# A change to a kernel

A Trainium2 kernel in Tile. Each change is traced through the code before it is run; then its result is given, and at the end why.

## The inputs

From the reference program:

~~~python
D_MODEL = 1024
BATCH = 1
SEQ = 1024
DEPTH = 2
A_WIDTH = D_MODEL // 2
A_GROUPS = 4
A_GROUP_DIM = A_WIDTH // A_GROUPS
CHUNK = 128
B_WIDTH = D_MODEL // 2
POOL_WINDOWS = (2, 4, 8, 16)
B_GROUP_DIM = B_WIDTH // len(POOL_WINDOWS)
HEAD_DIM = 64
C_HEADS = (3 * D_MODEL) // (8 * HEAD_DIM)
C_WIDTH = C_HEADS * 2 * HEAD_DIM
D_PATTERNS = ((128, 1), (512, 4), (2048, 16))
D_HEADS_PER_GROUP = D_MODEL // (4 * HEAD_DIM)
D_HEADS = D_HEADS_PER_GROUP * len(D_PATTERNS)
D_QKV_WIDTH = D_HEADS * HEAD_DIM
D_OUT_WIDTH = D_HEADS_PER_GROUP * HEAD_DIM
Q_BLOCK = 128
ROPE_THETA = 500000.0
ROPE_DIM = HEAD_DIM // 4
D_FF = 2816
CONV_WIDTH = 3
EPS = 1e-6
MAX_POS_OFFSET = 1024
kernel_name = "hybrid_gmlp_pool_diffattn_dilated_block"
~~~

The reference program's inputs, by name, type and shape:

~~~text
x: float32 [1, 1024, 1024]
positions: int32 [1, 1024]
norm_mix: float32 [2, 1024]
norm_ffn: float32 [2, 1024]
final_norm: float32 [1024]
even_w_in: float32 [1, 1024, 1536]
gmlp_v_gain: float32 [1, 512]
gmlp_w_s: float32 [1, 4, 128, 128]
gmlp_b_s: float32 [1, 4, 128]
pool_w: float32 [1, 4, 128, 128]
pool_scale: float32 [1, 512]
even_w_out: float32 [1, 1024, 1024]
odd_w_in: float32 [1, 1024, 4608]
lambda_q1: float32 [1, 64]
lambda_k1: float32 [1, 64]
lambda_q2: float32 [1, 64]
lambda_k2: float32 [1, 64]
subln_gain: float32 [1, 128]
odd_w_out: float32 [1, 1024, 1024]
ffn_w_up: float32 [2, 1024, 5632]
ffn_conv_w: float32 [2, 3, 1, 2816]
ffn_conv_b: float32 [2, 2816]
ffn_w_down: float32 [2, 2816, 1024]
~~~

## The kernel

This version passes the check below. Parts that the changes do not touch are left out, as marked.

~~~python
import functools
import math
from contextlib import ExitStack
import concourse.bass as bass
import concourse.tile as tile
from concourse import mybir
from concourse.masks import make_identity
from concourse._compat import with_exitstack
F32 = mybir.dt.float32
F32R = mybir.dt.float32r
I32 = mybir.dt.int32
AF = mybir.ActivationFunctionType
ALU = mybir.AluOpType
PSUM = bass.MemoryType.PSUM
DRAM = bass.MemoryType.DRAM
P = 128
D = 1024
S = 1024
KT = D // P
HF = 512
FF = 2816
NFF = FF // P
CHUNKS = (2, 4, 4, 4, 4, 4)
EPS = 1e-6
NEG = -1.0e30
LAMBDA_INIT = 0.8 - 0.6 * math.exp(-0.3)
ROPE_THETA = 500000.0
WINDOWS = (2, 4, 8, 16)
QK_C = (0, 1, 2, 3, 4, 5)
QK_D = (6, 7, 8, 9, 10, 11)
V_C = (12, 13, 14)
V_D = (15, 16, 17)
OUT_A = (6, 7, 0, 1, 2, 3)
OUT_B = (4, 5)
PC_MIX = (0, 8)
PC_FFN = (16, 24)
PC_FIN = 32
PC_VG = 40
PC_PS = 44
PC_SUB = 48
PC_CB = (49, 71)
PC_CW = (93, 159)
NPC = 225
CC_INV = 0
CC_SGN = 1
CC_CNT = 2
NCC = 2 + 15
NARROW = (18432 - 16512 - 512) // 4
@with_exitstack
def tile_block(
    ctx: ExitStack,
    tc: tile.TileContext,
    xT,
# ... lines 54 to 64 left out
    w_ooutb,
    w_up,
    w_dn,
    out,
):
    nc = tc.nc
    V, A, G, T = nc.vector, nc.scalar, nc.gpsimd, nc.tensor
    const = ctx.enter_context(tc.tile_pool(name="const", bufs=1))
    dram = ctx.enter_context(tc.tile_pool(name="dram", bufs=1, space=DRAM))
    wraw_p = ctx.enter_context(tc.tile_pool(name="wraw", bufs=2))
    wsp_p = ctx.enter_context(tc.tile_pool(name="wsp", bufs=4))
    hn_p = ctx.enter_context(tc.tile_pool(name="hn", bufs=1))
    ps_mm = ctx.enter_context(tc.tile_pool(name="ps_mm", bufs=2, space=PSUM))
    ident = const.tile([P, P], F32, name="ident")
    make_identity(nc, ident)
    narrow = const.tile([P, NARROW], F32, name="narrow")
# ... lines 81 to 88 left out
    def pcol(c):
        return prm_sb[:, c : c + 1]
    hph, hpl = (
        [[hn_p.tile([P, 2, HF], F32R, name=f"hp{x}_{m}_{h}") for h in range(2)] for m in range(KT // 2)] for x in "hl"
    )
    hnh, hnl = ([[t[k // 2][h][:, k % 2, :] for h in range(2)] for k in range(KT)] for t in (hph, hpl))
    h_dram = dram.tile([KT, P, S], F32, name="h_dram")
    y_dram = dram.tile([KT, P, S], F32, name="y_dram")
    u_dram = dram.tile([S, 3, 4, 66], F32, name="u_dram")
    a_dram = dram.tile([NFF, P, S], F32, name="a_dram")
    def w_tiles():
        return [wsp_p.tile([P, 1024], F32R, tag=f"w{x}", name=f"w{x}") for x in "hl"]
    class Weights:
        def __init__(self, src, ncol=2048):
            self.w = ncol // 2
            self.parts = []
            for i in range(2):
                raw = wraw_p.tile([P, self.w], F32, tag="raw", name="raw")
                nc.sync.dma_start(raw, src[:, i * self.w : (i + 1) * self.w])
                wh, wl = (t[:, : self.w] for t in w_tiles())
                A.copy(wh, raw)
                V.tensor_sub(wl, raw, wh.bitcast(F32))
                self.parts.append((wh, wl))
        def __call__(self, o, n):
            i, o = o // self.w, o % self.w
            return [t[:, o : o + n] for t in self.parts[i]]
    load_w = Weights
    ahead = {}
    def get_w(src, i, key, ncol=2048):
        return ahead.pop((key, i)) if (key, i) in ahead else load_w(src[i], ncol)
    def load_ahead(src, i, key, ncol=2048):
        ahead[key, i] = load_w(src[i], ncol)
    ps_turn = [0]
    def ps_acc(name):
        ps_turn[0] = (ps_turn[0] + 1) % 3
        if ps_turn[0]:
            return ps_mx.tile([P, HF], F32, tag="mx", name=name)
        return ps_mm.tile([P, HF], F32, tag="mm", name=name)
    def mm3(ps, lh, ll, rh, rl, first, last, more=False):
        T.matmul(ps, lh, rh, start=first, stop=False, skip_group_check=more)
        T.matmul(ps, lh, rl, start=False, stop=False, skip_group_check=more)
        T.matmul(ps, ll, rh, start=False, stop=last, skip_group_check=more)
    def proj_T(ps, w, c0, half, ncol=256, kts=None):
        kts = range(KT) if kts is None else kts
        n = len(kts)
        for i, kt in enumerate(kts):
            mm3(ps, *w(i * ncol + c0, P), hnh[kt][half], hnl[kt][half], i == 0, i == n - 1)
    def split(hi, lo, src):
        A.copy(hi, src)
        V.tensor_sub(lo, src, hi.bitcast(F32))
    def rsqrt(pool, y, v, n, wide=P):
        t = pool.tile([P, wide], F32, tag="rs_t", name="rs_t", bufs=1)
        t = t[:, :n]
        V.tensor_scalar(y.bitcast(I32), v.bitcast(I32), 1, None, op0=ALU.logical_shift_right)
        V.tensor_scalar(y.bitcast(I32), y.bitcast(I32), -1, 0x5F3759DF, op0=ALU.mult, op1=ALU.add)
        for _ in range(3):
            V.tensor_tensor(t, y, y, op=ALU.mult)
            V.scalar_tensor_tensor(t, t, -0.5, v, op0=ALU.mult, op1=ALU.mult)
            V.scalar_tensor_tensor(y, t, 1.5, y, op0=ALU.add, op1=ALU.mult)
    class Norm:
        def __init__(self, pool):
            self.pool = pool
            self.sums = {}
        def add(self, c0, kt, src):
            w = src.shape[-1]
            if kt == 0:
                self.sums[c0] = self.pool.tile([P, w], F32, tag="nsum", name="nsum", bufs=2)
                A.activation(self.sums[c0], src, AF.Square)
            else:
                sq = self.pool.tile([P, w], F32, tag="nsq", name="nsq", bufs=2)
                A.activation(sq, src, AF.Square)
                V.tensor_add(self.sums[c0], self.sums[c0], sq)
        def stats(self, c0):
            s = self.sums[c0]
            n = s.shape[-1] // P
            ps = ps_sm.tile([P, HF], F32, tag="sm", name="ps_n")
            for j in range(n):
                T.matmul(ps[:, j : j + 1], s[:, j * P : (j + 1) * P], ones, start=True, stop=True)
            v = self.pool.tile([P, P], F32, tag="n_v", name="n_v", bufs=2)
            y = self.pool.tile([P, P], F32, tag="n_y", name="n_y", bufs=2)
            V.tensor_scalar(v[:, :n], ps[:, :n], 1.0 / D, EPS, op0=ALU.mult, op1=ALU.add)
            rsqrt(self.pool, y[:, :n], v[:, :n], n)
            rb = self.pool.tile([P, n, P], F32, tag="nsq", name="n_rb", bufs=2)
            V.tensor_copy(rb, y[:, :n].unsqueeze(2).to_broadcast([P, n, P]))
            pb = ps_sm.tile([P, HF], F32, tag="sm", name="ps_b")
            for j in range(n):
                T.matmul(pb[:, j * P : (j + 1) * P], rb[:, j, :], ident, start=True, stop=True)
            return pb[:, : n * P], y
        def apply(self, c0, srcs, gcol):
            pb, _ = self.stats(c0)
            w = srcs[0].shape[-1]
            half, o = c0 // HF, c0 % HF
            for kt in range(KT):
                t = self.pool.tile([P, w], F32, tag="nt", name="n_t", bufs=2)
                V.scalar_tensor_tensor(t, srcs[kt], pcol(gcol + kt), pb, op0=ALU.mult, op1=ALU.mult)
                split(hnh[kt][half][:, o : o + w], hnl[kt][half][:, o : o + w], t)
    def rope_tables(cosT, sinT, ang, n, tmp):
        posi = n.bitcast(I32)
        for b in range(4):
            nc.sync.dma_start(posi[b * 32 : b * 32 + 32], pos[b % 2].partition_broadcast(32))
        V.tensor_copy(ang, posi)
        V.tensor_scalar(ang, ang, cst_sb[:, CC_INV : CC_INV + 1], None, op0=ALU.mult)
        magic = 12582912.0
        V.tensor_scalar(n, ang, 1.0 / (2 * math.pi), magic, op0=ALU.mult, op1=ALU.add)
        V.tensor_scalar(n, n, magic, None, op0=ALU.subtract)
        c1 = 6.28125
        c2 = 0.00193500518798828125
        c3 = 2 * math.pi - c1 - c2
        for c in (c1, c2, c3):
            V.scalar_tensor_tensor(ang, n, -c, ang, op0=ALU.mult, op1=ALU.add)
        pif = 3.1415925
        V.tensor_scalar(ang, ang, pif, -pif, op0=ALU.min, op1=ALU.max)
        A.activation(tmp, ang, AF.Abs)
        A.activation(sinT, ang, AF.Sin)
        A.activation(cosT, tmp, AF.Sin, bias=halfpi, scale=-1.0)
        V.tensor_scalar(sinT, sinT, cst_sb[:, CC_SGN : CC_SGN + 1], None, op0=ALU.mult)
    class FFN:
        def __init__(self, layer, stack):
            self.layer = layer
            hp = stack.enter_context(tc.tile_pool(name=f"ffh{layer}", bufs=1, reuse_waits="tile"))
            self.raw_p = stack.enter_context(tc.tile_pool(name=f"ffr{layer}", bufs=4, reuse_waits="tile"))
            self.np = tc.tile_pool(name=f"ffn{layer}", bufs=1, reuse_waits="tile")
            self.tile = lambda x, m, h, t: hp.tile([P, 2, HF], t, tag=f"{x}{m}{h}", name=f"{x}_{m}_{h}")
            self.H = self.blocks("h", F32)
            self.hT = self.rows(self.H)
            self.norm = Norm(self.np.__enter__())
            self.forms = {}
        def blocks(self, x, t):
            return [[self.tile(x, m, h, t) for h in range(2)] for m in range(KT // 2)]
        def rows(self, blocks):
            return [[blocks[k // 2][h][:, k % 2, :] for h in range(2)] for k in range(KT)]
        def add(self, kt, half, ps):
            h = self.hT[kt][half]
            V.tensor_tensor(h, ps, h, op=ALU.add)
            self.norm.add(half * HF, kt, h)
            nc.sync.dma_start(h_dram[kt, :, half * HF : (half + 1) * HF], h)
        def apply(self, half):
            pb, _ = self.norm.stats(half * HF)
            H = self.H
            if half == 0:
                self.X = self.blocks("x", F32R)
            X = self.X
# ... lines 231 to 238 left out
            def scaled(m):
                for kt in (2 * m, 2 * m + 1):
                    t = self.hT[kt][half]
                    V.scalar_tensor_tensor(t, t, pcol(PC_FFN[self.layer] + kt), pb, op0=ALU.mult, op1=ALU.mult)
            def put(name, m, src):
                hi, lo = self.B[name]
                split(hi[m], lo[m], src)
            if half == 0:
                for m in range(4):
                    scaled(m)
                    put("b11" if m < 2 else "b21", m % 2, H[m][0])
                return
            for m in range(2):
                scaled(m)
# ... lines 253 to 263 left out
            self.B["t4"] = [[self.tile("h", m, 1, F32R) for m in ms] for ms in ((0, 1), (2, 3))]
# ... lines 265 to 267 left out
        def raw(self, j):
            f = self.forms[j] = {}
            src = w_up[self.layer, j].rearrange("p (k x c) -> p k x c", x=2, c=P)
            for i, x in enumerate("ag"):
                f[x] = self.raw_p.tile([P, 1024], F32, tag="wr", name="wr")
                nc.sync.dma_start(f[x].rearrange("p (k c) -> p k c", c=P), src[:, :, i, :])
        def hi(self, j, n, src):
            t = self.forms[j][n] = [x[:, : src.shape[-1]] for x in w_tiles()] + [src]
            A.copy(t[0], src)
        def lo(self, j, n):
            h, l, src = self.forms[j][n]
            V.tensor_sub(l, src, h.bitcast(F32))
        def form(self, j, n, part):
            if part == 1:
                return self.lo(j, n)
            if n == 0:
                self.raw(j)
            f = self.forms[j]
            a, g = f["a"], f["g"]
            c0, c1 = slice(0, HF), slice(HF, S)
            if n == 0:
                self.hi(j, 0, a)
            elif n == 1:
                q = f["q"] = wraw_p.tile([P, 1024], F32, tag="raw", name="q")
                V.tensor_add(q[:, c0], g[:, c0], g[:, c1])
                V.tensor_add(q[:, c1], q[:, c0], a[:, c0])
                self.hi(j, 1, q)
            elif n == 2:
                q = f["q"]
                V.tensor_add(q[:, c0], a[:, c0], g[:, c0])
                V.tensor_add(q[:, c1], q[:, c1], a[:, c1])
                self.hi(j, 2, q)
            else:
                self.hi(j, 3, g[:, c1])
        def forms_of(self, j, n):
            self.form(j, n, 0)
            self.form(j, n, 1)
        def ahead(self, i):
            for j in range(2):
                self.forms_of(j, i)
        PRODUCTS = {
# ... lines 309 to 311 left out
        def product(self, j, n):
            st = self.st.setdefault(j, {})
            tile_n, block, b, opens = self.PRODUCTS[n]
            bank = {2: "y", 3: "z", 5: "z"}.get(n, "x")
            if opens:
                st[bank] = ps_mm.tile([P, HF], F32, tag="mm", name="ps_x") if n == 1 else ps_mx.tile(
                    [P, HF], F32, tag="mx", name=f"ps_{bank}")
            wh, wl, _ = self.forms[j][tile_n]
            bh, bl = self.B[b]
            for k in range(4):
                c = slice(block * HF + k * P, block * HF + (k + 1) * P)
                mm3(st[bank], wh[:, c], wl[:, c], bh[k // 2][:, k % 2, :], bl[k // 2][:, k % 2, :], opens and k == 0, k == 3, not opens)
            self.read(j, n, st)
        def read(self, j, n, st):
            ep = self.ep
            def copy(key, bank):
                st[key] = ep.tile([P, HF], F32, tag="sb", name=f"f_{key}", bufs=5)
                A.copy(st[key], st[bank])
            if n == 1:
                copy("x1", "x")
            elif n == 2:
                st["a"] = ep.tile([P, P + S], F32, tag="f_a", name="f_a", bufs=2)
                G.memset(st["a"][:, 0:2], 0.0)
                V.tensor_tensor(st["a"][:, 2 : 2 + HF], st["y"], st["x1"], op=ALU.add)
            elif n == 3:
                copy("z1", "z")
            elif n == 4:
                copy("u2", "x")
            elif n == 5:
                V.tensor_tensor(st["a"][:, 2 + HF : 2 + S], st["z"], st["u2"], op=ALU.add)
            elif n == 6:
                st["g1"] = ep.tile([P, HF], F32, tag="sb", name="f_g1", bufs=5)
                V.tensor_tensor(st["g1"], st["x"], st["z1"], op=ALU.add)
        def conv(self, j):
            st, a = self.st[j], self.st[j]["a"]
            cw = PC_CW[self.layer] + 3 * j
            acc = st["acc"] = self.H[j % 4][0].rearrange("p a b -> p (a b)")
            A.activation(acc, a[:, 2 : 2 + S], AF.Identity, bias=pcol(PC_CB[self.layer] + j), scale=pcol(cw + 2))
            V.scalar_tensor_tensor(acc, a[:, 1 : 1 + S], pcol(cw + 1), acc, op0=ALU.mult, op1=ALU.add)
            V.scalar_tensor_tensor(acc, a[:, 0:S], pcol(cw), acc, op0=ALU.mult, op1=ALU.add)
            A.activation(acc, acc, AF.Gelu_apprx_tanh)
        def gate(self, j):
            st = self.st.pop(j)
            acc = st["acc"]
            V.scalar_tensor_tensor(acc[:, :HF], acc[:, :HF], -1.0, st["x"], op0=ALU.mult, op1=ALU.mult)
            V.scalar_tensor_tensor(acc[:, HF:], acc[:, HF:], -1.0, st["g1"], op0=ALU.mult, op1=ALU.mult)
            nc.sync.dma_start(a_dram[j], acc)
        def up(self):
            self.st = {}
            both = (0, 1)
            for n in (1, 2):
                for j in both:
                    self.product(j, n)
            for j in both:
                self.forms_of(j, 2)
            for n in (3, 4):
                for j in both:
                    self.product(j, n)
            for j in both:
                self.forms_of(j, 3)
            for n in (5, 6):
                for j in both:
                    self.product(j, n)
                    if n == 5:
                        self.conv(j)
                    else:
                        self.forms_of(2, j)
            for j in both:
                self.product(j, 7)
                self.gate(j)
                self.forms_of(2, 2 + j)
            for j in range(2, NFF):
                nxt = j + 1 if j + 1 < NFF else None
                def form(n, part):
                    if nxt is not None:
                        self.form(nxt, n, part)
                self.product(j, 1)
                if j > 2:
                    self.form(j, 3, 1)
                self.product(j, 2)
                if j > 2:
                    self.gate(j - 1)
                form(0, 0)
                if nxt is None:
                    self.fetch(0)
                self.product(j, 4)
                form(0, 1)
                if nxt is None:
                    self.residual(0)
                self.product(j, 3)
                form(1, 0)
                self.product(j, 6)
                form(1, 1)
                if nxt is None:
                    self.residual(1)
                self.product(j, 5)
                form(2, 0)
                if nxt is None:
                    load_ahead(w_dn[self.layer], 0, f"dn{self.layer}")
                    self.fetch(1)
                self.product(j, 7)
                self.conv(j)
                form(2, 1)
                form(3, 0)
            self.gate(NFF - 1)
        FIRST = [sum(CHUNKS[:c]) for c in range(len(CHUNKS))]
        def residual(self, i):
            new = [[self.tile("x", m, h, F32) for h in range(2)] for m in (2 * i, 2 * i + 1)]
            self.xT = (self.xT if i else []) + [[t[:, k, :] for t in pair] for pair in new for k in range(2)]
            for kt in range(4 * i, 4 * i + 4):
                for half in range(2):
                    nc.sync.dma_start(self.xT[kt][half], h_dram[kt, :, half * HF : (half + 1) * HF])
        def fetch(self, c):
            if c >= len(CHUNKS):
                return
            for i in range(CHUNKS[c]):
                raw = self.raw_p.tile([P, 2, HF], F32, tag="wr", name="ar")
                nc.sync.dma_start(raw.rearrange("p a b -> p (a b)"), a_dram[self.FIRST[c] + i])
                split(hph[i][c % 2], hpl[i][c % 2], raw)
        def down(self, c, norm, after, follow):
# ... lines 432 to 434 left out
            ws = {}
            def mm(n, c0, w):
                wi = n * P // ncol
                if wi not in ws:
                    ws[wi] = get_w(w_dn[self.layer], tiles + wi, f"dn{self.layer}")
                ps = ps_acc("ps_d")[:, :w]
                half, o = c0 // HF, c0 % HF
# ... lines 442 to 445 left out
                h = self.xT[n][half][:, o : o + w]
                V.tensor_tensor(h, ps, h, op=ALU.add)
                if last:
                    norm.add(c0, n, h)
            if not last:
                for n in range(KT):
                    for half in range(2):
                        mm(n, half * HF, HF)
                return
            for c0, w in ((0, HF), (HF, HF)) if follow else ((0, HF), (HF, HF // 2), (HF + HF // 2, HF // 2)):
                for n in range(KT):
                    mm(n, c0, w)
                    if c0 == HF and n % 4 == 3 and follow:
                        load_ahead(*follow[n // 4])
                after(norm, c0, [self.xT[k][c0 // HF][:, c0 % HF : c0 % HF + w] for k in range(KT)])
        def run(self, after, follow=()):
            self.np.__exit__(None, None, None)
            with tc.tile_pool(name=f"ffe{self.layer}", bufs=1, reuse_waits="tile") as self.ep:
                self.up()
            with tc.tile_pool(name=f"ffm{self.layer}", bufs=1, reuse_waits="tile") as np_:
                norm = Norm(np_)
                for c in range(len(CHUNKS)):
                    if c > 0:
                        self.fetch(c + 1)
                    self.down(c, norm, after, follow)
    def out_proj(ff):
        for pair in range(2):
            ws = [get_w(w_eout, pair * 2 + i, "eout") for i in range(2)]
            for half in range(2):
                for i in range(2):
                    for n in range(2):
                        kt = (pair * 2 + i) * 2 + n
                        ps = ps_acc("ps_o")
                        proj_T(ps, ws[i], n * P, half)
                        ff.add(kt, half, ps)
                    if pair == 1 and half == 1:
                        ff.ahead(i)
                if pair == 1:
                    ff.apply(half)
    def odd_mixer():
        stack = ExitStack()
        with stack:
            ent = stack.enter_context
            qk_p = ent(tc.tile_pool(name="od_qk", bufs=2))
            st_p = ent(tc.tile_pool(name="od_st", bufs=1))
            op = ent(tc.tile_pool(name="od", bufs=1))
            wk = ent(tc.tile_pool(name="od_wk", bufs=2))
            sm = ent(tc.tile_pool(name="od_sm", bufs=4))
            ps_sc = ent(tc.tile_pool(name="ps_sc", bufs=3, space=PSUM))
            ps_sm = ent(tc.tile_pool(name="ps_s3", bufs=3, space=PSUM))
            cosT = op.tile([P, HF], F32, name="cosT")
            sinT = op.tile([P, HF], F32, name="sinT")
            rope_tables(cosT, sinT, *[wk.tile([P, HF], F32, tag="P", name=f"r_{x}", bufs=3) for x in range(3)])
            zm = op.tile([P, S], F32, name="zm")
# ... lines 500 to 502 left out
            band = op.tile([P, 256], F32, name="band")
# ... lines 504 to 508 left out
            band4 = op.tile([P, 256], F32, name="band4")
            kq = wk.tile([P, 256], I32, tag="sw", name="kq", bufs=2)
            G.iota(kq, pattern=[[1, 256]], base=256, channel_multiplier=-1)
            V.tensor_scalar(kq, kq, 3, None, op0=ALU.bitwise_and)
            V.tensor_copy(band4, kq)
            V.tensor_scalar(band4, band4, 1.0, NEG, op0=ALU.min, op1=ALU.mult)
            G.affine_select(out=band4[:, P:], in_=band4[:, P:], compare_op=ALU.is_ge, fill=NEG, base=0,
                            pattern=[[-1, P]], channel_multiplier=1)
            lb = wk.tile([P, 4, 64], F32, tag="o", name="lb")
            A.dma_start(lb, lams.partition_broadcast(P))
            ld = narrow[:, 266:268]
            lj = wk.tile([P, 2, 64], F32, tag="o", name="lj")
# ... lines 521 to 527 left out
            class Proj:
                def __init__(self, wi, perm):
                    self.perm = perm
                    self.w = get_w(w_oin, wi, "oin")
                    self.raws = [qk_p.tile([P, S], F32, tag=f"qk{c}", name=f"qk{c}") for c in range(2)]
                    self.rp = wk.tile([P, HF], F32, tag="rp", name="rp", bufs=1)
                def rows(self, c, half):
                    b = (c * 2 + half) * 32
                    return self.rp[b : b + 32], self.raws[c][48:80, half * HF : (half + 1) * HF]
                def half(self, half):
                    for c in range(2):
                        ps = ps_mm.tile([P, HF], F32, tag="mm", name="ps_qk")
                        proj_T(ps, self.w, c * P, half)
                        A.copy(self.raws[c][:, half * HF : (half + 1) * HF], ps)
                        nc.sync.dma_start(*self.rows(c, half))
                def rope(self):
                    rp = self.rp
                    sw = wk.tile([P, HF], F32, tag="sw", name="sw", bufs=2)
                    V.stream_shuffle(sw, rp, swap)
                    V.tensor_tensor(sw, sw, sinT, op=ALU.mult)
                    V.tensor_tensor(rp, rp, cosT, op=ALU.mult)
                    V.tensor_add(rp, rp, sw)
                    for c in range(2):
                        for half in range(2):
                            packed, own = self.rows(c, half)
                            nc.sync.dma_start(own, packed)
                def stacks(self):
                    qs = [st_p.tile([P, S], F32R, tag=f"qs{x}", name=f"qs{x}") for x in range(2)]
                    kh = [st_p.tile([P, S], F32R, tag=f"kh{x}", name=f"kh{x}") for x in range(2)]
                    kl = [st_p.tile([P, S], F32R, tag=f"kl{x}", name=f"kl{x}") for x in range(2)]
                    lo, hi = slice(0, 64), slice(64, 128)
                    q, k = self.raws
                    def vw(ap):
                        return ap.rearrange("p (l r) -> p r l", r=4) if self.perm else ap
                    def dst(ap):
                        return ap.rearrange("p (r l) -> p r l", r=4) if self.perm else ap
# ... lines 564 to 571 left out
            class Values:
                def __init__(self, wi, perm):
                    self.perm = perm
                    self.w = get_w(w_oin, wi, "oin")
                    self.v = [wk.tile([P, KT, P], F32, tag="v", name="v", bufs=4) for _ in range(2)]
                    if perm:
                        self.dram = dram.tile([S, 256], F32, tag="v_dram", name="v_dram", bufs=2)
                def half(self, half):
                    for p in range(2):
                        ps = ps_mm.tile([P, 2, 256], F32, tag="mm", name="ps_vv")
# ... lines 582 to 592 left out
                        vt = wk.tile([P, 2, 256], F32, tag="sw", name="vt", bufs=2)
# ... lines 594 to 600 left out
            def scores(sc, qs, kh, kl, qo, ko):
                q, k = qs[:, qo : qo + P], slice(ko, ko + sc.shape[-1])
                T.matmul(sc, q, kh[:, k], start=True, stop=False)
                T.matmul(sc, q, kl[:, k], start=False, stop=True)
            def dilated(g, jj, v, qs, kh, kl):
                perm = g > 0
                late = None
                for blk in range(8):
# ... lines 609 to 620 left out
                    us = sm.tile([P, 2, 66], F32, tag="us", name="us", bufs=4)
                    pt = wk.tile([P, 2, 256], F32, tag="P", name="pt", bufs=3)
                    for x in range(2):
                        sc = ps_sc.tile([P, HF], F32, tag="sc", name="sc_d")
# ... lines 625 to 633 left out
            def apply_d(g, jj, v, pt, us, nb, kb0, rows):
                tr = ps_sm.tile([P, 4, P], F32, tag="sm", name="tr_d")
# ... lines 636 to 638 left out
                at = wk.tile([P, 4, P], F32, tag="aT", name="at_d", bufs=3)
                V.tensor_copy(at[:, : 2 * nb, :], tr[:, : 2 * nb, :])
                av = ps_sm.tile([P, 2, P], F32, tag="sm", name="av_d")
# ... lines 642 to 648 left out
            def combine(t):
                uf = wk.tile([P, 3, 4, 66], F32, tag="P", name="uf", bufs=3)
                nc.sync.dma_start(uf, u_dram[t * P : (t + 1) * P])
                nmx, ssum = uf[:, :, :, 64], uf[:, :, :, 65]
                nm = sm.tile([P, 4], F32, tag="nm", name="nm", bufs=2)
                V.tensor_reduce(out=nm, in_=nmx.rearrange("p g h -> p h g"), op=ALU.min, axis=mybir.AxisListType.X)
                wg = sm.tile([P, 3, 4], F32, tag="wg", name="wg", bufs=2)
# ... lines 656 to 663 left out
                o = wk.tile([P, 4, 64], F32, tag="od", name="od_o", bufs=2)
# ... lines 665 to 667 left out
            def combined(t, o):
                tr = ps_sm.tile([P, 2, P], F32, tag="sm", name="tr_y")
                for x in range(2):
                    T.transpose(tr[:, x, :], o[:, x * 2 : x * 2 + 2, :].rearrange("p a b -> p (a b)"), ident)
                ys = wk.tile([P, 2, P], F32, tag="oj", name="ys", bufs=1)
                A.copy(ys, tr)
                nc.sync.dma_start(y_dram[6:8, :, t * P : (t + 1) * P].rearrange("x p t -> p x t"), ys)
            def differential(c, v, qs, kh, kl):
                late = []
                for half in range(2):
                    o_sb = wk.tile([P, 4, P], F32, tag="o", name="o_sb")
                    ssq = sm.tile([P, 8], F32, tag="ssq", name="ssq", bufs=2)
                    for q in range(4):
# ... lines 681 to 685 left out
                        for x in range(2):
                            pt = wk.tile([P, S], F32, tag="P", name="pt_c", bufs=3)
                            nmx = sm.tile([P, 2], F32, tag="nmx", name="nmx")
                            ssum = sm.tile([P, 1], F32, tag="ssum", name="ssum")
                            for ch in range(nch):
                                sc = ps_sc.tile([P, HF], F32, tag="sc", name="sc_c")
# ... lines 692 to 701 left out
                        cf = sm.tile([P, 1], F32, tag="cf", name="cf", bufs=3)
                        rs1 = sm.tile([P, 1], F32, tag="rs1", name="rs1")
# ... lines 704 to 715 left out
            def apply_c(v, i, a, rs1, o, ssq):
                av = ps_sm.tile([P, P], F32, tag="sm", name="av_c")
                for j0 in range(0, i + 1, 4):
                    n = min(4, i + 1 - j0)
                    tr = ps_sm.tile([P, 4, P], F32, tag="sm", name="tr_c")
                    for k in range(n):
                        T.transpose(tr[:, k, :], a[:, (j0 + k) * P : (j0 + k + 1) * P], ident)
                    at = wk.tile([P, 4, P], F32, tag="aT", name="at_c", bufs=3)
# ... lines 724 to 728 left out
                junk = wk.tile([P, P], F32, tag="oj", name="oj", bufs=1)
                A.activation(junk, av, AF.Square, scale=rs1, accum_out=ssq)
            def finish_c(c, half, o_sb, ssq):
                rst = sm.tile([P, 8], F32, tag="rst", name="rst", bufs=2)
# ... lines 733 to 735 left out
                tr = ps_sm.tile([P, 4, P], F32, tag="sm", name="tr_o")
# ... lines 737 to 739 left out
                y = wk.tile([P, HF], F32, tag="y", name="y", bufs=1)
# ... lines 741 to 761 left out
            def fetch_y(half):
                for kt in OUT_A[::2]:
                    yr = wraw_p.tile([P, 2, HF], F32, tag="raw", name="yr")
                    src = y_dram[kt : kt + 2, :, half * HF : (half + 1) * HF]
                    nc.sync.dma_start(yr, src.rearrange("k p t -> p k t"))
                    for x in range(2):
                        split(hnh[kt + x][half], hnl[kt + x][half], yr[:, x, :])
                load_ahead(w_oouta, half, "oouta", 1536)
            project(0)
            project(1)
            for n, (kind, a, b) in enumerate(items):
# ... lines 773 to 778 left out
                else:
                    differential(a * 2 + b, v, *stacks)
                late = None
                if n == 7:
                    for t in range(8):
                        nxt = combine(t)
                        if late is not None:
                            late()
                        late = nxt
                if n + 2 < len(items):
                    project(n + 2)
                if late is not None:
                    late()
                if n + 2 == len(items):
                    fetch_y(1)
            for pair in range(2):
                ws = [get_w(w_oouta, pair * 2 + i, "oouta", 1536) for i in range(2)]
                for half in range(2):
                    sl = slice(half * HF, (half + 1) * HF)
                    for n in range(4):
                        kt = pair * 4 + n
                        part = wk.tile([P, HF], F32, tag="sw", name="part", bufs=2)
                        nc.sync.dma_start(part, h_dram[kt, :, sl])
                        ps = ps_mm.tile([P, HF], F32, tag="mm", name="ps_o1")
                        proj_T(ps, ws[n // 2], n % 2 * P, half, kts=OUT_A)
                        V.tensor_tensor(part, ps, part, op=ALU.add)
                        nc.sync.dma_start(h_dram[kt, :, sl], part)
    banks = ExitStack()
    ps_mx = banks.enter_context(tc.tile_pool(name="ps_mx0", bufs=4, space=PSUM))
    ps_sm = banks.enter_context(tc.tile_pool(name="ps_sm0", bufs=2, space=PSUM))
    QT = HF // 2
    even = ExitStack()
    evr = even.enter_context(tc.tile_pool(name="ev_r", bufs=1))
    r_row = [evr.tile([P, HF], F32, name=f"r_row{h}") for h in range(2)]
    r_col = evr.tile([P, P], F32, name="r_col")[:, :KT]
    with ExitStack() as x0:
        xt = []
        for q in range(4):
            xp = x0.enter_context(tc.tile_pool(name=f"x{q}", bufs=1))
            xt.append([xp.tile([P, QT], F32, name=f"x_{q}_{kt}") for kt in range(KT)])
        nrm = Norm(x0.enter_context(tc.tile_pool(name="x_n", bufs=1)))
        for q in range(4):
            for kt in range(KT):
                nc.sync.dma_start(xt[q][kt], xT[kt, :, q * QT : (q + 1) * QT])
            if q < 2:
                load_ahead(w_ein, q, "ein")
        for q in range(4):
# ... lines 826 to 831 left out
            for kt in range(KT):
                nrm.add(q * QT, kt, xt[q][kt])
            pb, y = nrm.stats(q * QT)
            A.copy(r_row[half][:, sl], pb)
            V.tensor_copy(r_col[:, q * 2 : q * 2 + 2], y[:, :2])
    with tc.tile_pool(name="ev_v", bufs=1) as evv, tc.tile_pool(name="ev", bufs=1) as ev, tc.tile_pool(
        name="ev2", bufs=2
    ) as ev2:
        v_sb = evv.tile([P, KT, 512], F32, name="v_sb")
        yb = [ev.tile([P, S], F32, name=f"yb_{g}") for g in range(4)]
        ya = [ev.tile([P, S], F32, name=f"ya_{g}") for g in range(4)]
        wst = ev.tile([P, 4, P], F32, name="wst")
        bsb = ev.tile([P, 4, P], F32, name="bsb")
        pwr = ev.tile([P, 4, P], F32, name="pwr")
        pwh = ev.tile([P, 4, P], F32R, name="pwh")
        pwl = ev.tile([P, 4, P], F32R, name="pwl")
# ... lines 848 to 868 left out
        vs = ev.tile([P, P], F32, name="vs")[:, :8]
        vy = ev.tile([P, P], F32, name="vy")[:, :8]
        for t in range(KT):
            junk = ev2.tile([P, 512], F32, tag="junk", name="junk")
# ... lines 873 to 877 left out
        PADW = 16
        for c in range(2):
            w = load_w(w_ein[2 + c])
            for n in range(2):
                g = c * 2 + n
                win = WINDOWS[g]
                xp = ev2.tile([P, P + S], F32, tag="xp", name="xp")[:, : PADW + S]
# ... lines 885 to 892 left out
                while sh < win:
                    nx = ev2.tile([P, P + S], F32, tag="pw", name="pw")[:, : PADW + S]
# ... lines 895 to 898 left out
                pooled = ev2.tile([P, S], F32, tag="pl", name="pl", bufs=1)
                ph = ev2.tile([P, S], F32R, tag="ph", name="ph", bufs=1)
                pl_ = ev2.tile([P, S], F32R, tag="plo", name="plo", bufs=1)
# ... lines 902 to 906 left out
                for half in range(2):
                    sl = slice(half * HF, (half + 1) * HF)
                    ps = ps_sm.tile([P, HF], F32, tag="sm", name="ps_pw")
                    mm3(ps, pwh[:, g, :], pwl[:, g, :], ph[:, sl], pl_[:, sl], True, True)
                    V.tensor_scalar(yb[g][:, sl], ps, pcol(PC_PS + g), None, op0=ALU.mult)
        for half in range(2):
            for g in range(4):
                ps = ps_sm.tile([P, HF], F32, tag="sm", name="ps_mx")
# ... lines 915 to 925 left out
        for half in range(2):
            sl = slice(half * HF, (half + 1) * HF)
            for g in range(4):
                ps = ps_acc("ps_u")
                proj_T(ps, wu[g // 2], (g % 2) * P, half)
                gu = ev2.tile([P, HF], F32, tag="junk", name="gu")
                V.tensor_tensor(gu, ps, r_row[half], op=ALU.mult)
                A.activation(gu, gu, AF.Gelu_apprx_tanh)
                V.tensor_tensor(ya[g][:, sl], ya[g][:, sl], gu, op=ALU.mult)
                if half == 1 and g % 2 == 1:
                    load_ahead(w_eout, g // 2, "eout")
            for g in range(4):
                split(hnh[4 + g][half], hnl[4 + g][half], yb[g][:, sl])
            for g in range(4):
                split(hnh[g][half], hnl[g][half], ya[g][:, sl])
    even.close()
    def after0(nrm, c0, hs):
        nrm.apply(c0, hs, PC_MIX[1])
        for kt in range(KT):
            nc.sync.dma_start(h_dram[kt, :, c0 : c0 + HF], hs[kt])
    with ExitStack() as stack:
        ff = FFN(0, stack)
        for half in range(2):
            for kt in range(KT):
                nc.sync.dma_start(ff.hT[kt][half], xT[kt, :, half * HF : (half + 1) * HF])
        out_proj(ff)
        ff.run(after0, follow=[(w_oin, QK_D[0], "oin"), (w_oin, V_D[0], "oin")])
    banks.close()
    odd_mixer()
    def after1(nrm, c0, hs):
        pb, _ = nrm.stats(c0)
        for kt in range(KT):
            V.scalar_tensor_tensor(hs[kt], hs[kt], pcol(PC_FIN + kt), pb, op0=ALU.mult, op1=ALU.mult)
            nc.sync.dma_start(out[kt, :, c0 : c0 + hs[kt].shape[-1]], hs[kt])
    with ExitStack() as stack:
        ps_mx = stack.enter_context(tc.tile_pool(name="ps_mx1", bufs=4, space=PSUM))
        ps_sm = stack.enter_context(tc.tile_pool(name="ps_sm1", bufs=2, space=PSUM))
        ff = FFN(1, stack)
        for half in range(2):
            for kt in range(KT):
                nc.sync.dma_start(ff.hT[kt][half], h_dram[kt, :, half * HF : (half + 1) * HF])
        w = load_w(w_ooutb)
        for half in range(2):
            for kt in range(KT):
                ps = ps_acc("ps_o2")
                proj_T(ps, w, kt * P, half, ncol=S, kts=OUT_B)
                ff.add(kt, half, ps)
            ff.ahead(half)
            ff.apply(half)
        ff.run(after1)
def _tiles(w, ncol):
    k, n = w.shape
    return w.reshape(k // P, P, n // ncol, ncol).transpose(2, 1, 0, 3).reshape(n // ncol, P, k // P * ncol)
def _layout(i):
    import numpy as np
    r = {}
    r["xT"] = i["x"][0].T.reshape(KT, P, S)
    r["pos"] = i["positions"].reshape(2, HF).astype(np.int32)
    def col(v):
        return v.reshape(-1, P).T
    cols = [col(i["norm_mix"][0]), col(i["norm_mix"][1]), col(i["norm_ffn"][0]), col(i["norm_ffn"][1]),
            col(i["final_norm"]), col(i["gmlp_v_gain"][0]), col(i["pool_scale"][0]), col(i["subln_gain"][0])]
# ... lines 988 to 1027 left out
_ORDER = ["xT", "pos", "prm", "cst", "lams", "w_ein", "ws_t", "b_s", "pool_w", "w_eout", "w_oin", "w_oouta", "w_ooutb", "w_up", "w_dn"]
def kernel(**inputs):
# ... lines 1030 to 1034 left out
    args = [nc.dram_tensor(f"in_{n}", arrays[n].shape, mybir.dt.from_np(arrays[n].dtype), kind="ExternalInput").ap()
            for n in _ORDER]
    out = nc.dram_tensor("out_t", (KT, P, S), F32, kind="ExternalOutput").ap()
# ... lines 1038 to 1043 left out
~~~

## The check

Each version is built for the chip and then run in the instruction-level simulator with its race detector on. The run must end, and the outputs must be finite and agree with the reference within bounds. A version can fail by a data race, a semaphore race, a deadlock, NaN or inf, wrong values, a read of memory that it has not written, or a refusal by the build. The simulator fills memory that was never written with NaN and refuses most reads of bytes that still belong to an earlier tile. Tile gives a tile its slot at its first write; tiles of one tag take their slots in the order in which the code first writes them, while other ready work may be reordered; a deadlock over slots is found when the kernel is built.

## Change 1, to the kernel above

~~~diff
--- before.py
+++ after.py
@@ -69,12 +69,14 @@
 ):
     nc = tc.nc
     V, A, G, T = nc.vector, nc.scalar, nc.gpsimd, nc.tensor
-    const = ctx.enter_context(tc.tile_pool(name="const", bufs=1))
-    dram = ctx.enter_context(tc.tile_pool(name="dram", bufs=1, space=DRAM))
-    wraw_p = ctx.enter_context(tc.tile_pool(name="wraw", bufs=2))
-    wsp_p = ctx.enter_context(tc.tile_pool(name="wsp", bufs=4))
-    hn_p = ctx.enter_context(tc.tile_pool(name="hn", bufs=1))
-    ps_mm = ctx.enter_context(tc.tile_pool(name="ps_mm", bufs=2, space=PSUM))
+    def pool(name, **kw):
+        return tc.tile_pool(name=name, reuse_waits="tile", **kw)
+    const = ctx.enter_context(pool(name="const", bufs=1))
+    dram = ctx.enter_context(pool(name="dram", bufs=1, space=DRAM))
+    wraw_p = ctx.enter_context(pool(name="wraw", bufs=2))
+    wsp_p = ctx.enter_context(pool(name="wsp", bufs=4))
+    hn_p = ctx.enter_context(pool(name="hn", bufs=1))
+    ps_mm = ctx.enter_context(pool(name="ps_mm", bufs=2, space=PSUM))
     ident = const.tile([P, P], F32, name="ident")
     make_identity(nc, ident)
     narrow = const.tile([P, NARROW], F32, name="narrow")
@@ -205,9 +207,9 @@
     class FFN:
         def __init__(self, layer, stack):
             self.layer = layer
-            hp = stack.enter_context(tc.tile_pool(name=f"ffh{layer}", bufs=1, reuse_waits="tile"))
-            self.raw_p = stack.enter_context(tc.tile_pool(name=f"ffr{layer}", bufs=4, reuse_waits="tile"))
-            self.np = tc.tile_pool(name=f"ffn{layer}", bufs=1, reuse_waits="tile")
+            hp = stack.enter_context(pool(name=f"ffh{layer}", bufs=1))
+            self.raw_p = stack.enter_context(pool(name=f"ffr{layer}", bufs=4))
+            self.np = pool(name=f"ffn{layer}", bufs=1)
             self.tile = lambda x, m, h, t: hp.tile([P, 2, HF], t, tag=f"{x}{m}{h}", name=f"{x}_{m}_{h}")
             self.H = self.blocks("h", F32)
             self.hT = self.rows(self.H)
@@ -267,10 +269,11 @@
                 put("t4", m, H[m + 2][0])
         def raw(self, j):
             f = self.forms[j] = {}
-            src = w_up[self.layer, j].rearrange("p (k x c) -> p k x c", x=2, c=P)
             for i, x in enumerate("ag"):
                 f[x] = self.raw_p.tile([P, 1024], F32, tag="wr", name="wr")
-                nc.sync.dma_start(f[x].rearrange("p (k c) -> p k c", c=P), src[:, :, i, :])
+                nc.sync.dma_start(f[x].rearrange("p (k c) -> p k c", c=P), self.columns(j, i))
+        def columns(self, j, i):
+            return w_up[self.layer, j].rearrange("p (k x c) -> p k x c", x=2, c=P)[:, :, i, :]
         def hi(self, j, n, src):
             t = self.forms[j][n] = [x[:, : src.shape[-1]] for x in w_tiles()] + [src]
             A.copy(t[0], src)
@@ -280,7 +283,7 @@
         def form(self, j, n, part):
             if part == 1:
                 return self.lo(j, n)
-            if n == 0:
+            if j not in self.forms or n == 1 and j in self.early:
                 self.raw(j)
             f = self.forms[j]
             a, g = f["a"], f["g"]
@@ -302,9 +305,17 @@
         def forms_of(self, j, n):
             self.form(j, n, 0)
             self.form(j, n, 1)
+        early = (2, 3)
         def ahead(self, i):
-            for j in range(2):
-                self.forms_of(j, i)
+            for j in (2 * i, 2 * i + 1):
+                if j not in self.early:
+                    self.forms_of(j, 0)
+                    continue
+                a = wraw_p.tile([P, 1024], F32, tag="raw", name="a")
+                nc.sync.dma_start(a.rearrange("p (k c) -> p k c", c=P), self.columns(j, 0))
+                self.forms[j] = {}
+                self.hi(j, 0, a)
+                self.lo(j, 0)
         PRODUCTS = {
             1: (0, 0, "b11", True), 2: (0, 1, "b21", True), 3: (1, 0, "d", True), 4: (1, 1, "e", False),
             5: (2, 1, "b22", False), 6: (2, 0, "t3", False), 7: (3, 0, "t4", False),
@@ -314,8 +325,7 @@
             tile_n, block, b, opens = self.PRODUCTS[n]
             bank = {2: "y", 3: "z", 5: "z"}.get(n, "x")
             if opens:
-                st[bank] = ps_mm.tile([P, HF], F32, tag="mm", name="ps_x") if n == 1 else ps_mx.tile(
-                    [P, HF], F32, tag="mx", name=f"ps_{bank}")
+                st[bank] = self.banks.pop(0)
             wh, wl, _ = self.forms[j][tile_n]
             bh, bl = self.B[b]
             for k in range(4):
@@ -324,24 +334,28 @@
             self.read(j, n, st)
         def read(self, j, n, st):
             ep = self.ep
-            def copy(key, bank):
-                st[key] = ep.tile([P, HF], F32, tag="sb", name=f"f_{key}", bufs=5)
-                A.copy(st[key], st[bank])
-            if n == 1:
-                copy("x1", "x")
+            if n in (1, 3):
+                st[n] = ep.tile([P, HF], F32, tag="sb", name=f"f_s{n}", bufs=6)
+                A.copy(st[n], st["x" if n == 1 else "z"])
             elif n == 2:
-                st["a"] = ep.tile([P, P + S], F32, tag="f_a", name="f_a", bufs=2)
-                G.memset(st["a"][:, 0:2], 0.0)
-                V.tensor_tensor(st["a"][:, 2 : 2 + HF], st["y"], st["x1"], op=ALU.add)
-            elif n == 3:
-                copy("z1", "z")
+                if j not in self.early:
+                    self.open_a(j)
+                to = st[1] if j in self.early else st["a"][:, 2 : 2 + HF]
+                V.tensor_tensor(to, st["y"], st[1], op=ALU.add)
+                self.banks.append(st["y"])
             elif n == 4:
-                copy("u2", "x")
+                A.copy(st[1], st["x"])
             elif n == 5:
-                V.tensor_tensor(st["a"][:, 2 + HF : 2 + S], st["z"], st["u2"], op=ALU.add)
+                V.tensor_tensor(st["a"][:, 2 + HF : 2 + S], st["z"], st[1], op=ALU.add)
+                self.banks.append(st["z"])
             elif n == 6:
-                st["g1"] = ep.tile([P, HF], F32, tag="sb", name="f_g1", bufs=5)
-                V.tensor_tensor(st["g1"], st["x"], st["z1"], op=ALU.add)
+                V.tensor_tensor(st[3], st["x"], st[3], op=ALU.add)
+        def open_a(self, j):
+            st = self.st[j]
+            st["a"] = self.ep.tile([P, P + S], F32, tag="f_a", name="f_a", bufs=2)
+            G.memset(st["a"][:, 0:2], 0.0)
+            if j in self.early:
+                A.copy(st["a"][:, 2 : 2 + HF], st[1])
         def conv(self, j):
             st, a = self.st[j], self.st[j]["a"]
             cw = PC_CW[self.layer] + 3 * j
@@ -354,14 +368,22 @@
             st = self.st.pop(j)
             acc = st["acc"]
             V.scalar_tensor_tensor(acc[:, :HF], acc[:, :HF], -1.0, st["x"], op0=ALU.mult, op1=ALU.mult)
-            V.scalar_tensor_tensor(acc[:, HF:], acc[:, HF:], -1.0, st["g1"], op0=ALU.mult, op1=ALU.mult)
+            self.banks.append(st["x"])
+            V.scalar_tensor_tensor(acc[:, HF:], acc[:, HF:], -1.0, st[3], op0=ALU.mult, op1=ALU.mult)
             nc.sync.dma_start(a_dram[j], acc)
         def up(self):
             self.st = {}
+            self.banks = [ps_mm.tile([P, HF], F32, tag="mm", name=f"ps_u{i}") for i in range(2)]
+            self.banks += [ps_mx.tile([P, HF], F32, tag="mx", name=f"ps_u{i + 2}") for i in range(4)]
             both = (0, 1)
-            for n in (1, 2):
-                for j in both:
-                    self.product(j, n)
+            for j in both:
+                self.product(j, 1)
+                self.product(j, 2)
+            for j in both:
+                self.forms_of(j, 1)
+            for j in self.early:
+                self.product(j, 1)
+                self.product(j, 2)
             for j in both:
                 self.forms_of(j, 2)
             for n in (3, 4):
@@ -374,8 +396,8 @@
                     self.product(j, n)
                     if n == 5:
                         self.conv(j)
-                    else:
-                        self.forms_of(2, j)
+                    elif j == 1:
+                        self.forms_of(2, 1)
             for j in both:
                 self.product(j, 7)
                 self.gate(j)
@@ -383,12 +405,16 @@
             for j in range(2, NFF):
                 nxt = j + 1 if j + 1 < NFF else None
                 def form(n, part):
-                    if nxt is not None:
+                    if nxt is not None and not (n == 0 and nxt in self.early):
                         self.form(nxt, n, part)
-                self.product(j, 1)
+                if j in self.early:
+                    self.open_a(j)
+                else:
+                    self.product(j, 1)
                 if j > 2:
                     self.form(j, 3, 1)
-                self.product(j, 2)
+                if j not in self.early:
+                    self.product(j, 2)
                 if j > 2:
                     self.gate(j - 1)
                 form(0, 0)
@@ -460,9 +486,9 @@
                 after(norm, c0, [self.xT[k][c0 // HF][:, c0 % HF : c0 % HF + w] for k in range(KT)])
         def run(self, after, follow=()):
             self.np.__exit__(None, None, None)
-            with tc.tile_pool(name=f"ffe{self.layer}", bufs=1, reuse_waits="tile") as self.ep:
+            with pool(name=f"ffe{self.layer}", bufs=1) as self.ep:
                 self.up()
-            with tc.tile_pool(name=f"ffm{self.layer}", bufs=1, reuse_waits="tile") as np_:
+            with pool(name=f"ffm{self.layer}", bufs=1) as np_:
                 norm = Norm(np_)
                 for c in range(len(CHUNKS)):
                     if c > 0:
@@ -486,13 +512,13 @@
         stack = ExitStack()
         with stack:
             ent = stack.enter_context
-            qk_p = ent(tc.tile_pool(name="od_qk", bufs=2))
-            st_p = ent(tc.tile_pool(name="od_st", bufs=1))
-            op = ent(tc.tile_pool(name="od", bufs=1))
-            wk = ent(tc.tile_pool(name="od_wk", bufs=2))
-            sm = ent(tc.tile_pool(name="od_sm", bufs=4))
-            ps_sc = ent(tc.tile_pool(name="ps_sc", bufs=3, space=PSUM))
-            ps_sm = ent(tc.tile_pool(name="ps_s3", bufs=3, space=PSUM))
+            qk_p = ent(pool(name="od_qk", bufs=2))
+            st_p = ent(pool(name="od_st", bufs=1))
+            op = ent(pool(name="od", bufs=1))
+            wk = ent(pool(name="od_wk", bufs=2))
+            sm = ent(pool(name="od_sm", bufs=4))
+            ps_sc = ent(pool(name="ps_sc", bufs=3, space=PSUM))
+            ps_sm = ent(pool(name="ps_s3", bufs=3, space=PSUM))
             cosT = op.tile([P, HF], F32, name="cosT")
             sinT = op.tile([P, HF], F32, name="sinT")
             rope_tables(cosT, sinT, *[wk.tile([P, HF], F32, tag="P", name=f"r_{x}", bufs=3) for x in range(3)])
@@ -804,19 +830,19 @@
                         V.tensor_tensor(part, ps, part, op=ALU.add)
                         nc.sync.dma_start(h_dram[kt, :, sl], part)
     banks = ExitStack()
-    ps_mx = banks.enter_context(tc.tile_pool(name="ps_mx0", bufs=4, space=PSUM))
-    ps_sm = banks.enter_context(tc.tile_pool(name="ps_sm0", bufs=2, space=PSUM))
+    ps_mx = banks.enter_context(pool(name="ps_mx0", bufs=4, space=PSUM))
+    ps_sm = banks.enter_context(pool(name="ps_sm0", bufs=2, space=PSUM))
     QT = HF // 2
     even = ExitStack()
-    evr = even.enter_context(tc.tile_pool(name="ev_r", bufs=1))
+    evr = even.enter_context(pool(name="ev_r", bufs=1))
     r_row = [evr.tile([P, HF], F32, name=f"r_row{h}") for h in range(2)]
     r_col = evr.tile([P, P], F32, name="r_col")[:, :KT]
     with ExitStack() as x0:
         xt = []
         for q in range(4):
-            xp = x0.enter_context(tc.tile_pool(name=f"x{q}", bufs=1))
+            xp = x0.enter_context(pool(name=f"x{q}", bufs=1))
             xt.append([xp.tile([P, QT], F32, name=f"x_{q}_{kt}") for kt in range(KT)])
-        nrm = Norm(x0.enter_context(tc.tile_pool(name="x_n", bufs=1)))
+        nrm = Norm(x0.enter_context(pool(name="x_n", bufs=1)))
         for q in range(4):
             for kt in range(KT):
                 nc.sync.dma_start(xt[q][kt], xT[kt, :, q * QT : (q + 1) * QT])
@@ -834,7 +860,7 @@
             pb, y = nrm.stats(q * QT)
             A.copy(r_row[half][:, sl], pb)
             V.tensor_copy(r_col[:, q * 2 : q * 2 + 2], y[:, :2])
-    with tc.tile_pool(name="ev_v", bufs=1) as evv, tc.tile_pool(name="ev", bufs=1) as ev, tc.tile_pool(
+    with pool(name="ev_v", bufs=1) as evv, pool(name="ev", bufs=1) as ev, pool(
         name="ev2", bufs=2
     ) as ev2:
         v_sb = evv.tile([P, KT, 512], F32, name="v_sb")
@@ -958,8 +984,8 @@
             V.scalar_tensor_tensor(hs[kt], hs[kt], pcol(PC_FIN + kt), pb, op0=ALU.mult, op1=ALU.mult)
             nc.sync.dma_start(out[kt, :, c0 : c0 + hs[kt].shape[-1]], hs[kt])
     with ExitStack() as stack:
-        ps_mx = stack.enter_context(tc.tile_pool(name="ps_mx1", bufs=4, space=PSUM))
-        ps_sm = stack.enter_context(tc.tile_pool(name="ps_sm1", bufs=2, space=PSUM))
+        ps_mx = stack.enter_context(pool(name="ps_mx1", bufs=4, space=PSUM))
+        ps_sm = stack.enter_context(pool(name="ps_sm1", bufs=2, space=PSUM))
         ff = FFN(1, stack)
         for half in range(2):
             for kt in range(KT):
~~~

### Trace

1. Hunks in order.
 - The helper `pool` adds `reuse_waits="tile"` to const, dram, wraw, wsp, hn and ps_mm. Later hunks do the same for the odd, even, x, ps_mx, ps_sm, ffe and ffm pools.
 - `raw` is split, and `columns(j, i)` returns the DRAM view.
 - `form` calls `raw(j)` when j is absent from `forms`, or when n is 1 and j is in `early = (2, 3)`.
 - `ahead(0)` forms tile 0 of j = 0, 1. `ahead(1)` forms tile 0 of j = 2, 3 through a `wraw` tile `a`.
 - PSUM tiles come from the list `self.banks` (2 mm, 4 mx).
 - `read` reuses `st[1]` and `st[3]`, and tag `sb` goes from 5 to 6 buffers. `open_a` is new.
 - `gate` returns the x bank. `up` moves products 1 and 2 of j = 2, 3 forward and skips them in the loop.

2. Names. `Norm.__init__(self, pool)` and `rsqrt(pool, ...)` shadow the helper only locally and never call it. `self.banks` is an attribute apart from the outer ExitStack `banks`. Each call passes name once. Closed.

3. Are the early weights the same bytes? `columns(j, 0)` is the old `src[:, :, 0, :]`, the "a" half. `hi` makes `[wh, wl, a]`, and `lo` reads `src` = a immediately. Tile 0 was formerly made from `f["a"]`, so the values are equal.

4. Does `raw(2)` erase something still needed? It sets `forms[2] = {}`. It first runs in `forms_of(2, 1)`, in the n = 6 pass at j = 1. `product(2,1)` and `product(2,2)`, the only users of tile 0 in `PRODUCTS`, were issued earlier. For j = 3, `form(1, 0)` inside trip j = 2 calls `raw(3)`, also after its two products. Only `form(0, ...)` is skipped for nxt = 3. At trip 3, nxt = 4 is absent from `forms`, so `form(4, 0, 0)` loads. At trip 4, 5 is absent likewise, and so on to 21. For j = 0, 1, `forms_of(j, 1)` finds j present and outside `early`, so `a` and `g` stay. Closed.

5. wsp slots, 4 per tag.
 - Layer 0, pair 1: two `Weights` hold 4. After i = 0 of half 1, ws[0] frees 2 for (0,0) and (1,0). After i = 1, ws[1] frees 2 for (2,0) and (3,0).
 - Layer 1: `w` holds 2, `ahead(0)` takes the other 2, and `ahead(1)` comes after the last projection with `w`.
 - `up`: products 1, 2 of j = 0, 1 free two, taken by (0,1), (1,1). Early products free two, taken by (0,2), (1,2). Products 3, 4 free two for (0,3), (1,3).
 - `product(0,6)` frees one before (2,1). `product(0,7)` precedes (2,2), and `product(1,7)` precedes (2,3).
 - Trip 2: (2,1), (2,2), (2,3) live. (3,1) takes a free slot, and (3,2) comes after `product(2,5)`.
 - Trip 3: (4,0) is the fourth. (4,1) follows `product(3,3)`.
 No request waits on a later release.

6. wraw, 2 slots. The two `a` tiles end at their `lo`. Then q of 0 and q of 1 take both and end after `forms_of(j, 2)`. q of 2 comes later. raw_p, 4 slots: `ahead(0)` fills all four, and these end at `forms_of(0,3)` and `forms_of(1,3)`, ahead of `raw(2)`. `raw(3)` uses the other two, and `raw(4)` follows the last reads of 2. No cycle.

7. Bank list, starting [0,1,2,3,4,5].
 - (0,1) x=0. (0,2) y=1, returned. (1,1) x=2. (1,2) y=3, returned: [4,5,1,3].
 - (2,1) x=4. (2,2) y=5, returned. (3,1) x=1. (3,2) y=3, returned: [5,3].
 - (0,3) z=5, (1,3) z=3: []. Products 4 open nothing. Products 5 return 5 and 3. Gates return 0 and 2: [5,3,0,2].
 - Trip 2: `product(2,3)` pops 5, `product(2,5)` returns it: [3,0,2,5]. Trip 3: gate(2) adds 4, z pops 3 and returns it: [0,2,5,4,3].
 - Trip 4: x=0; y=2, returned; gate(3) adds 1. At most four are held from then on.
 `pop(0)` is never called on an empty list. First pops follow creation order within each tag.

8. Could a reopened bank lose a live sum? Each append stands after the vector read of that bank. Tile's access history orders the next `start=True` matmul behind that read. The output is a full 512-column fp32 bank, and the Trainium skill's PSUM page says `first_mm` clears exactly that bank on the written quadrants. No other group shares it. Each product's last matmul has stop=True, and continuing products pass `more=True`. During `up` no one else asks for mm or mx. `down` then waits for those six tiles' last reads, all of which are issued earlier.

9. Scratch values. x1 goes to `st[1]`. For j = 0, 1 and j ≥ 4 the y sum goes to `a`, then `A.copy(st[1], st["x"])` at n = 4 replaces x1 after its only use. For j = 2, 3 the y sum is in `st[1]`, and `open_a(j)` copies it to `a` at the start of the trip, ahead of `product(j, 4)`. n = 5 reads `st[1]` = u2. n = 6 makes g1 in place in `st[3]`, and nobody needs z1 later. In-place elementwise vector ops have one PSUM input and one SBUF input, which is legal. G.memset touches SBUF only.

10. Does conv read unwritten bytes of `a`? It reads columns 0..1025: 0..1 memset, 2..513 from n = 2 or `open_a`, 514..1025 from n = 5. In trips 2 and 3 all precede `conv`. f_a has two slots, and `open_a(2)` follows conv(0) and conv(1). Closed.

11. sb, 6 slots: s1 of 0..3 is four, s3 of 0, 1 makes six. s1 of 0, 1 ends at n = 5, s3 of 0, 1 at the gates, before s3 of 2. Exactly enough.

12. Space, growth 2048 bytes in ffe. FFN phase: hn 65536, wsp 32768, wraw 8192, h and x 65536, raw_p 16384 gives 188416. ident and narrow add 1920. ffe is 12288 + 9216 = 21504. Sum 211840. The odd phase for comparison: 106496 + 1920 + qk 16384 + stacks 24576 + op 10240 + wk 50176 = 209792, plus at least 2112 for `us` and about 800 for the small tags, near 212700. That phase fits already, and hidden constants count in both. The budget is about 208 KiB. Fits.

13. Are H and B intact for the early products? b11 and b21 are put in `apply(0)` and stay for every j. conv writes `H[j % 4][0]` only after all `apply` reads. The middle of `apply` is left out, but it is unchanged.

14. `reuse_waits="tile"` was already accepted for the FFN pools and now also covers PSUM pools. Tile still generates the waits, per tile. ps_sc over the closed ps_mx0 depends on this. No printed line shows a lost wait.

15. Forecast. No fault follows from the printed lines. The riskiest new access is `A.copy(st[1], st["x"])` over the parked early sum, closed by `self.open_a(j)` at the top of the trip. The remaining uncertainty is in the wider per-tile reuse mode and the tight bank and sb counts. A pass is expected.

Verdict before the run: it passes the check (chance of passing: 79 in 100).

### Result

The version passed the check. It also gave the right result on a Trainium2 chip.

## Why change 1 passed

A near version deadlocked:

~~~text
DeadlockException: Deadlock detected!
Tile f_a_2442 (needed by I-2443, InstMemset from kernel.py::344) is waiting for a slot of tag 'f_a' (without tag= or offset=, a tile's tag is its name) of pool 'ffe0' (bufs=2); all of that tag's slots are held by f_a_2370, f_a_2399.
Tile x_0_0_5084 (needed by I-5088, InstDMACopy from kernel.py::445) is waiting for a slot of tag 'x00' of pool 'ffh0' (bufs=1); all of that tag's slots are held by x_0_0_2095.
Tile x_1_0_5086 (needed by I-5092, InstDMACopy from kernel.py::445) is waiting for a slot of tag 'x10' of pool 'ffh0' (bufs=1); all of that tag's slots are held by x_1_0_2097.
[cut]
~~~

From that version to this one (the hunks that bear on the fault; one other is left out):

~~~diff
--- before.py
+++ after.py
@@ -335,24 +335,26 @@
         def read(self, j, n, st):
             ep = self.ep
-            def copy(key, bank):
-                st[key] = ep.tile([P, HF], F32, tag="sb", name=f"f_{key}", bufs=5)
-                A.copy(st[key], st[bank])
-            if n == 1:
-                copy("x1", "x")
+            if n in (1, 3):
+                st[n] = ep.tile([P, HF], F32, tag="sb", name=f"f_s{n}", bufs=6)
+                A.copy(st[n], st["x" if n == 1 else "z"])
             elif n == 2:
-                st["a"] = ep.tile([P, P + S], F32, tag="f_a", name="f_a", bufs=2)
-                G.memset(st["a"][:, 0:2], 0.0)
-                V.tensor_tensor(st["a"][:, 2 : 2 + HF], st["y"], st["x1"], op=ALU.add)
+                if j not in self.early:
+                    self.open_a(j)
+                to = st[1] if j in self.early else st["a"][:, 2 : 2 + HF]
+                V.tensor_tensor(to, st["y"], st[1], op=ALU.add)
                 self.banks.append(st["y"])
-            elif n == 3:
-                copy("z1", "z")
             elif n == 4:
-                copy("u2", "x")
+                A.copy(st[1], st["x"])
             elif n == 5:
-                V.tensor_tensor(st["a"][:, 2 + HF : 2 + S], st["z"], st["u2"], op=ALU.add)
+                V.tensor_tensor(st["a"][:, 2 + HF : 2 + S], st["z"], st[1], op=ALU.add)
                 self.banks.append(st["z"])
             elif n == 6:
-                st["g1"] = ep.tile([P, HF], F32, tag="sb", name="f_g1", bufs=5)
-                V.tensor_tensor(st["g1"], st["x"], st["z1"], op=ALU.add)
+                V.tensor_tensor(st[3], st["x"], st[3], op=ALU.add)
+        def open_a(self, j):
+            st = self.st[j]
+            st["a"] = self.ep.tile([P, P + S], F32, tag="f_a", name="f_a", bufs=2)
+            G.memset(st["a"][:, 0:2], 0.0)
+            if j in self.early:
+                A.copy(st["a"][:, 2 : 2 + HF], st[1])
         def conv(self, j):
             st, a = self.st[j], self.st[j]["a"]
@@ -406,5 +408,7 @@
                     if nxt is not None and not (n == 0 and nxt in self.early):
                         self.form(nxt, n, part)
-                if j not in self.early:
+                if j in self.early:
+                    self.open_a(j)
+                else:
                     self.product(j, 1)
                 if j > 2:
~~~

The tightest place is the two-slot tag `f_a`. `up` now issues products 1 and 2 of j = 2, 3 before `conv(0)` and `conv(1)`, the last readers of the first two `a` tiles.

The passing version parks those y sums in `st[1]` through `to = st[1] if j in self.early`. It opens `a` only at the top of trips 2 and 3, in `self.open_a(j)`, after both convs. The tag `sb` gets `bufs=6` for the parked sums.

The near version opened `st["a"]` for every j at n = 2. Its message has `f_a_2442`, at an `InstMemset`, waiting while `f_a_2370` and `f_a_2399` hold both slots: by code order, likely j = 2 against j = 0, 1.

The bank list closes the cycle. `product(0, 3)` pops the bank that `product(2, 2)` returned, so it waits for the vector add reading that bank. That add writes the blocked `a`, which waits for `conv(0)`, which needs the z sum of j = 0. The message names the slot wait; the rest follows from the code. The `x00` and `x10` waits are likely downstream. The deciding rule is that a slot is taken at first write and held until its tile's last use; the first half comes from the statement of the check, and the message shows both slots held.

The trace in hindsight. The forecast was right. Step 10 decided it, "`open_a(2)` follows conv(0) and conv(1)", with step 7's bank list and step 11's six `sb` slots. Recounted, these hold, as do 211840 and 209792 bytes in step 12.

Step 1 is false where it says "Later hunks do the same" for "ffe and ffm pools": both already had `reuse_waits="tile"`, and only the spelling changed.

Step 15 ranked the overwrite of `st[1]` as riskiest. The near run shows the `f_a` slot was the edge, which step 10 had closed.

Step 12's "about 800" for small tags was a guess, step 13 rested on left-out lines of `apply`, and step 14 on unseen behaviour of the reuse mode. The passed check and the chip run settle the space and wider-reuse doubts for this kernel.

To carry over. When products are moved ahead of the readers that free an earlier tile, count each tag's live tiles at every first write, and follow any hand-recycled PSUM bank back to the read that must release it.
